# A change to a kernel

A Trainium2 kernel in Tile. Each change is traced through the code before it is run; then its result is given, and at the end why.

## The inputs

From the reference program:

~~~python
D_MODEL = 1024
BATCH = 1
SEQ = 512
DEPTH = 2
CHUNK = 64
N_EVEN = (DEPTH + 1) // 2
N_ODD = DEPTH // 2
D_FF = 2816
DEEPNORM_ALPHA = (2 * DEPTH) ** 0.25
DEEPNORM_BETA = (8 * DEPTH) ** -0.25
LN_EPS = 1e-5
NEG_INF = -1e30
ATT_HEAD_DIM = 64
ATT_WIDTH = 3 * D_MODEL // 4
ATT_HEADS = ATT_WIDTH // ATT_HEAD_DIM
N_PREV_CHUNKS = 8
N_BAND = N_PREV_CHUNKS + 1
REL_CLIP = 128
SSM_WIDTH = D_MODEL - ATT_WIDTH
SSM_GROUP = 16
SSM_GROUPS = SSM_WIDTH // SSM_GROUP
SSM_STATE = 64
DT_MIN = 1e-3
DT_MAX = 1e-1
POOL_WINDOWS = (2, 4, 8, 16)
POOL_WIDTH = D_MODEL // 2
POOL_GROUP = POOL_WIDTH // len(POOL_WINDOWS)
SGU_WIDTH = D_MODEL - POOL_WIDTH
SGU_CHUNK = 128
SGU_HEADS = 4
SGU_HEAD_DIM = SGU_WIDTH // SGU_HEADS
AB_IN = 3 * ATT_WIDTH + SSM_WIDTH
CD_IN = POOL_WIDTH + 2 * SGU_WIDTH
kernel_name = 'hybrid_chunk_causal_encoder'
_first_inputs = setup_inputs
_narrow_inputs = setup_inputs
~~~

The reference program's inputs, by name, type and shape:

~~~text
x: float32 [1, 512, 1024]
ln_g: float32 [2, 3, 1024]
ln_b: float32 [2, 3, 1024]
ffn_w_gate: float32 [2, 2, 1024, 2816]
ffn_w_up: float32 [2, 2, 1024, 2816]
ffn_w_down: float32 [2, 2, 2816, 1024]
ab_w_in: float32 [1, 1024, 2560]
ab_w_out: float32 [1, 1024, 1024]
att_rel_bias: float32 [1, 12, 257]
ssm_a_re: float32 [1, 16, 64]
ssm_a_im: float32 [1, 16, 64]
ssm_log_dt: float32 [1, 16]
ssm_b_re: float32 [1, 16, 64, 16]
ssm_b_im: float32 [1, 16, 64, 16]
ssm_c_re: float32 [1, 16, 16, 64]
ssm_c_im: float32 [1, 16, 16, 64]
ssm_d: float32 [1, 256]
ssm_w_glu: float32 [1, 256, 256]
ssm_b_glu: float32 [1, 256]
cd_w_in: float32 [1, 1024, 1536]
cd_w_out: float32 [1, 1024, 1024]
pool_w: float32 [1, 4, 128, 128]
pool_scale: float32 [1, 512]
sgu_ln_g: float32 [1, 512]
sgu_ln_b: float32 [1, 512]
sgu_w_s: float32 [1, 4, 128, 128]
sgu_b_s: float32 [1, 4, 128]
~~~

## The kernel

This version passes the check below. Parts that the changes do not touch are left out, as marked.

~~~python
import math
from contextlib import contextmanager
from functools import partial
import concourse.bass as bass
import concourse.tile as tile
from concourse import mybir
from concourse.masks import make_identity
from concourse._compat import with_exitstack
F32 = mybir.dt.float32
F32R = mybir.dt.float32r
I32 = mybir.dt.int32
AF = mybir.ActivationFunctionType
ALU = mybir.AluOpType
P = 128
SEQ = 512
D = 1024
NT = SEQ // P
NK = D // P
DFF = 2816
NF = DFF // P
HEADS = 12
NPAIR = HEADS // 2
AW = 768
G = 16
GH = 16
SCH = 8
NC = SEQ // SCH
ALPHA = float(4 ** 0.25)
EPS = 1e-5
RAW = 4
LATE = 3
NEG = -1e30
GELU_C = math.sqrt(2.0 / math.pi)
QSLOTS = 9
S5STEPS = (0, 4, 2, 1, 1, 1, 1)
NSLOTS = 14
MAGIC = 12582912.0
# ... lines 38 to 43 left out
class Trunk:
    def __init__(self, ctx, tc):
        self.tc = tc
        self.nc = tc.nc
        self.const = ctx.enter_context(tc.tile_pool(name="const", bufs=1))
        self.ident = self.const.tile([P, P], F32, name="ident")
        make_identity(self.nc, self.ident)
        self.cst = self.const.tile([P, 2], F32, name="cst")
        self.nc.gpsimd.memset(self.cst[:, 0:1], -0.5)
        self.nc.gpsimd.memset(self.cst[:, 1:2], -1.0 / D)
        self.xp = ctx.enter_context(tc.tile_pool(name="xp", bufs=1))
        self.xh = self.xp.tile([P, NK, SEQ], F32R, name="xh")
        self.xl = self.xp.tile([P, NK, SEQ], F32R, name="xl")
        self.w = ctx.enter_context(tc.tile_pool(name="w", bufs=5))
        self.sm = ctx.enter_context(tc.tile_pool(name="sm", bufs=4))
        self.ps = ctx.enter_context(tc.tile_pool(name="psum", bufs=8, space=bass.MemoryType.PSUM))
        self.pending = []
        self.got, self.coming = [], []
        self.dram = ctx.enter_context(tc.tile_pool(name="dram", bufs=1, space=bass.MemoryType.DRAM))
    @contextmanager
    def as_written(self, *engines):
        ins = self.nc.cur_bb.bb.instructions
        last = ins[-1]
        yield
        start = next(k for k in reversed(range(len(ins))) if ins[k] is last) + 1
        info = mybir.DependencyInfo(mybir.DependencyClass.NoSync, mybir.DependencyReason.DATA)
        for e in engines:
            todo = [i for i in ins[start:] if i.engine == e]
            for a, b in zip(todo, todo[1:]):
                self.tc.add_manual_dep(b, a.name, info, reason="as_written")
    def bank(self):
        return self.ps.tile([P, 512], F32, tag="ps", name="ps")
    def split(self, src, hi, lo, scale=1.0):
        nc = self.nc
        nc.scalar.activation(out=hi, in_=src, func=AF.Copy, scale=scale)
        if isinstance(scale, float) and scale == 1.0:
            nc.vector.tensor_tensor(out=lo, in0=src, in1=hi.bitcast(F32), op=ALU.subtract)
        else:
            nc.vector.scalar_tensor_tensor(out=lo, in0=src, scalar=scale, in1=hi.bitcast(F32),
                                           op0=ALU.mult, op1=ALU.subtract)
    def load(self, ap, shape):
        if self.got:
            return self.got.pop(0)
        return self.halves(self.fetch(ap, shape), shape)
    def fetch(self, ap, shape):
        raw = self.w.tile([P] + shape, F32, tag="raw", name="raw", bufs=RAW)
        self.nc.sync.dma_start(raw, ap)
        return raw
    def halves(self, raw, shape):
        hi = self.w.tile([P] + shape, F32R, tag="whi", name="whi")
        lo = self.w.tile([P] + shape, F32R, tag="wlo", name="wlo")
        self.split(raw, hi, lo)
        return hi, lo
    def load_next(self):
        if self.coming:
            self.got, got = [], self.got
            got.append(self.load(*self.coming.pop(0)))
            self.got = got
    def mm3(self, ps, ah, al, bh, bl, start, stop, onto=False):
        mm = partial(self.nc.tensor.matmul, skip_group_check=onto)
        mm(ps, ah, bh, start=start, stop=False)
        mm(ps, ah, bl, start=False, stop=False)
        mm(ps, al, bh, start=False, stop=stop)
    def to_xt(self, t, src):
        for h in range(2):
            p = self.bank()
            for j in range(4):
                k = 4 * h + j
                self.nc.tensor.transpose(p[:, j * P:(j + 1) * P], src[:, k * P:(k + 1) * P], self.ident)
            pv = p.rearrange("p (j c) -> p j c", j=4)
            self.split(pv, self.xh[:, 4 * h:4 * h + 4, t * P:(t + 1) * P],
                       self.xl[:, 4 * h:4 * h + 4, t * P:(t + 1) * P])
    def rstd(self, var, scale, eps):
        nc = self.nc
        v = self.sm.tile([P, 2], F32, name="rs")
        nc.gpsimd.tensor_scalar(out=v[:, 0:1], in0=var, scalar1=scale, scalar2=eps, op0=ALU.mult, op1=ALU.add)
        nc.gpsimd.tensor_tensor(out=v[:, 1:2], in0=v[:, 0:1], in1=self.cst[:, 0:1], op=ALU.pow)
        return v[:, 1:2]
    def ln_params(self, g_ap, b_ap):
        g = self.w.tile([P, D], F32, tag="raw", name="lng", bufs=RAW)
        b = self.w.tile([P, D], F32, tag="raw", name="lnb", bufs=RAW)
        self.nc.sync.dma_start(g, g_ap.partition_broadcast(P))
        self.nc.sync.dma_start(b, b_ap.partition_broadcast(P))
        return g, b
    def ln_tile(self, t, z, p0, p1, yscale, g, b, out=None, spill=None):
        s = self.sm.tile([P, 6], F32, name="st")
        for h, p in enumerate((p0, p1)):
            self.add_to(z[:, h * 512:(h + 1) * 512], p, yscale, s[:, h:h + 1])
        self.ln_rest(t, z, s, (p0, p1), g, b, out, spill)
    def add_to(self, zz, p, scale, total=None):
        self.nc.vector.scalar_tensor_tensor(out=zz, in0=p, scalar=scale, in1=zz, op0=ALU.mult, op1=ALU.add,
                                            **({} if total is None else {"accum_out": total}))
    def ln_rest(self, t, z, s, junk, g, b, out=None, spill=None):
        nc = self.nc
        nmu = s[:, 2:3]
        nc.vector.scalar_tensor_tensor(out=nmu, in0=s[:, 0:1], scalar=s[:, 1:2], in1=self.cst[:, 1:2],
                                       op0=ALU.add, op1=ALU.mult)
        for h, p in enumerate(junk):
            nc.scalar.activation(out=p, in_=z[:, h * 512:(h + 1) * 512], func=AF.Square, bias=nmu,
                                 accum_out=s[:, 3 + h:4 + h])
        n = self.w.tile([P, D], F32, tag="zf", name="zf", bufs=2)
        nc.vector.scalar_tensor_tensor(out=n, in0=z, scalar=nmu, in1=g, op0=ALU.add, op1=ALU.mult)
        nc.gpsimd.tensor_tensor(out=s[:, 5:6], in0=s[:, 3:4], in1=s[:, 4:5], op=ALU.add)
        rs = self.rstd(s[:, 5:6], 1.0 / D, EPS)
        if out is not None:
            for h in range(2):
                c = slice(h * 512, h * 512 + 512)
                nc.vector.scalar_tensor_tensor(out=n[:, c], in0=n[:, c], scalar=rs, in1=b[:, c], op0=ALU.mult, op1=ALU.add)
                nc.sync.dma_start(out[:, c], n[:, c])
            return
        nc.vector.scalar_tensor_tensor(out=n, in0=n, scalar=rs, in1=b, op0=ALU.mult, op1=ALU.add)
        def finish():
            self.to_xt(t, n)
            if spill is not None:
                nc.scalar.activation(out=n, in_=n, func=AF.Copy, scale=ALPHA)
                nc.sync.dma_start(spill[t], n)
            else:
                nc.scalar.activation(out=z, in_=n, func=AF.Copy, scale=ALPHA)
        self.pending.append(finish)
    def flush(self, keep=0):
        while len(self.pending) > keep:
            self.pending.pop(0)()
    def cols(self, bks, stat, a=0, b=SEQ):
        for k in range(NK):
            for bk, f in bks:
                hi, lo = stat(k, f)
                self.mm3(bk[:, a:b], hi, lo, self.xh[:, k, a:b], self.xl[:, k, a:b], k == 0, k == NK - 1)
    def load_x(self, x, xt):
        raw = []
        for t in range(NT):
            self.nc.sync.dma_start(xt[t], x[t * P:(t + 1) * P])
            if t < 2:
                raw.append(self.fetch(*self.coming[t]))
        with self.as_written(mybir.EngineType.Activation, mybir.EngineType.DVE):
            for t in range(2):
                self.to_xt(t, xt[t])
                self.got.append(self.halves(raw[t], self.coming[t][1]))
        for t in range(2, NT):
            self.pending.append(lambda t=t: self.to_xt(t, xt[t]))
    def ffn(self, xt, wg, wu, wd, g_ap, b_ap, out=None, spill=None, fetch=None, side=None, res=4):
        nc, tc = self.nc, self.tc
        with tc.tile_pool(name="act", bufs=1, reuse_waits="tile") as ap, \
                tc.tile_pool(name="at", bufs=2, reuse_waits="tile") as at:
            late = LATE if side is not None else 0
            early = NF - 2 * late
            act = [ap.tile([P, 2, SEQ], F32R, name=f"act{f}") for f in range(early)]
            steps = iter(())
            with self.as_written(*([mybir.EngineType.PE] if late else [])):
                for fg in range(NF // 2):
                    if fg == 1 and late:
                        steps = side([ap.tile([P, 2048], F32R if i == LATE - 1 else F32, tag=f"late{i}", name=f"side{i}")
# ... lines 195 to 198 left out
                    if 2 * fg >= early:
                        a = ap.tile([P, 2, 2, SEQ], F32R, tag=f"late{fg - early // 2}", name="actl")
# ... lines 201 to 217 left out
                    for f in range(2):
                        th = at.tile([P, SEQ], F32, name="th")
# ... lines 220 to 227 left out
            def down(F, t, hi, lo, hs=(0, 1)):
                for h in hs:
                    self.mm3(bk[t][h], act[F][:, 0, t * P:t * P + P], act[F][:, 1, t * P:t * P + P],
                             hi[:, h * 512:h * 512 + 512], lo[:, h * 512:h * 512 + 512],
                             F == 0, F == NF - 1)
            for F in range(NF - res):
                hi, lo = self.load(wd[F * P:F * P + P], [D])
                for t in range(NT):
                    down(F, t, hi, lo)
            kept = [self.load(wd[F * P:F * P + P], [D]) for F in range(NF - res, NF)]
            g, b = self.ln_params(g_ap, b_ap)
            for t in range(NT):
                for h in range(2):
                    for r in range(res):
                        down(NF - res + r, t, *kept[r], hs=(h,))
                    self.flush(1)
                if t >= NT - 2:
                    self.load_next()
                self.ln_tile(t, xt[t], bk[t][0], bk[t][1], 0.25, g, b,
                             None if out is None else out[t * P:(t + 1) * P], spill)
    def ffn7(self, xt, wg, wu, wd, g_ap, b_ap, out=None, fetch=None, groups=(4, 4), res=4):
        nc, tc = self.nc, self.tc
        tt = nc.vector.tensor_tensor
        wv = wd.rearrange("(j two p) d -> two p j d", two=2, p=P)
        b11, b12, b21, b22 = (wv[i][:, :, c:c + 512] for i in range(2) for c in (0, 512))
        first = [sum(groups[:i]) for i in range(len(groups) + 1)]
        n7 = first[-1]
        with tc.tile_pool(name="act", bufs=1, reuse_waits="tile") as ap, \
                tc.tile_pool(name="at", bufs=2, reuse_waits="tile") as at:
            slots = {}
            def slot():
                return ap.tile([P, 2, 7, 256], F32R, tag="sl", name="sl", bufs=max(groups))
            def up(fg):
                bk, jobs = {}, []
                for m, W in enumerate((wg, wu)):
                    Wv = W.rearrange("(k p) f -> p k f", p=P)
                    for f in range(2):
                        bk[m, f] = self.bank()
# ... lines 266 to 279 left out
                else:
                    hb = at.tile([P, 8, 256], F32, name="hb")
                for f in range(2):
                    th = at.tile([P, SEQ], F32, name="th")
# ... lines 284 to 300 left out
                self.split(hb[:, 0:7], sl[:, 0], sl[:, 1])
            def part(b, banks, js, w, start, stop, onto=False):
                hi, lo = w
                for i, j in enumerate(js):
                    for t in range(2):
                        c = slice(t * P, t * P + P)
                        self.mm3(banks[t], slots[j][:, 0, b, c], slots[j][:, 1, b, c], hi[:, i], lo[:, i],
                                 start and i == 0, stop and i == len(js) - 1, onto)
            def down(gi):
                js = list(range(first[gi], first[gi + 1]))
                units = [js[i:i + 2] for i in range(0, len(js), 2)]
                Y, Z, X, V = ([self.bank() for _ in range(2)] for _ in range(4))
                def take(banks, half, col, scale):
                    for t in range(2):
                        self.add_to(xt[2 * half + t][:, col * 512:col * 512 + 512], banks[t], scale)
                held = []
                for u in units:
                    shape, rows = [len(u), 512], slice(u[0], u[-1] + 1)
                    at_end = u is units[0], u is units[-1]
                    w11, w12 = (ap.tile([P] + shape, F32, tag=n, name=n, bufs=2) for n in ("b11", "b12"))
# ... lines 321 to 326 left out
                    t1 = self.w.tile([P] + shape, F32, tag="raw", name="raw", bufs=RAW)
# ... lines 328 to 360 left out
            def rest(F, t, hi, lo, hs=(0, 1)):
                for h in hs:
                    self.mm3(bk[t][h], slots[F][0][:, t * P:t * P + P], slots[F][1][:, t * P:t * P + P],
                             hi[:, h * 512:h * 512 + 512], lo[:, h * 512:h * 512 + 512],
                             F == 2 * n7, F == NF - 1)
# ... lines 366 to 372 left out
            for t in range(NT):
# ... lines 374 to 379 left out
                self.ln_tile(t, xt[t], bk[t][0], bk[t][1], 0.25, g, b,
                             None if out is None else out[t * P:(t + 1) * P])
    def out_proj(self, W, stat, order, get_z, g_ap, b_ap, spill=None):
        Wv = W.rearrange("(c p) d -> p c d", p=P)
        groups = [order[i:i + 2] for i in range(0, 8, 2)]
        res = {}
        ba = []
        def part(bk, t, c, h, hi, lo, i):
            sh, sl = stat[c]
            self.mm3(bk, sh[:, t * P:t * P + P], sl[:, t * P:t * P + P], hi, lo, i == 0, i == 7)
        def fetch(grp, h):
            raw = Wv[:, grp[0]:grp[1] + 1, h * 512:h * 512 + 512]
            return self.load(raw, [2, 512])
# ... lines 393 to 417 left out
    def gelu2(self, y, out, tmp):
        nc = self.nc
        nc.scalar.activation(out=tmp, in_=y, func=AF.Square)
        nc.vector.tensor_scalar(out=tmp, in0=tmp, scalar1=0.044715, scalar2=1.0, op0=ALU.mult, op1=ALU.add)
        nc.vector.tensor_tensor(out=tmp, in0=tmp, in1=y, op=ALU.mult)
        nc.scalar.activation(out=tmp, in_=tmp, func=AF.Tanh, scale=GELU_C)
        nc.vector.scalar_tensor_tensor(out=out, in0=tmp, scalar=1.0, in1=y, op0=ALU.add, op1=ALU.mult)
# ... lines 425 to 439 left out
    def s5_prepare(self, pk_ap, slots):
        nc = self.nc
        c = self.const
        self.mag8 = c.tile([P, G], F32, name="mag8")
        self.bg = c.tile([P, 2], F32, name="bglu")
        self.s5d = {n: self.dram.tile([P, G * P], F32, name="s5" + n) for n in ("bh", "bl", "ch", "cl", "th", "tl")}
        self.s5r = [self.dram.tile([P, G * NC], F32, name=f"s5r{i}") for i in range(2)]
        self.us_d = self.dram.tile([SEQ, G * GH], F32, name="us_d")
        tt, ts, stt = nc.vector.tensor_tensor, nc.vector.tensor_scalar, nc.vector.scalar_tensor_tensor
        free = [[t, 0] for t in slots[:-1]]
        def take(*shape):
            n = math.prod(shape)
            for f in free:
                if f[1] + n <= 2048:
                    v = f[0][:, f[1]:f[1] + n]
                    f[1] += n
                    names = "abc"[:len(shape)]
                    return v if len(shape) == 1 else v.rearrange(
                        f"p ({' '.join(names)}) -> p {' '.join(names)}", **dict(zip(names, shape)))
            raise ValueError("no room")
# ... lines 460 to 470 left out
        def unit(cn, sn):
            tt(out=t1, in0=cn, in1=cn, op=ALU.mult)
            tt(out=t2, in0=sn, in1=sn, op=ALU.mult)
            tt(out=t1, in0=t1, in1=t2, op=ALU.add)
            ts(out=t1, in0=t1, scalar1=-0.5, scalar2=1.5, op0=ALU.mult, op1=ALU.add)
            tt(out=cn, in0=cn, in1=t1, op=ALU.mult)
            tt(out=sn, in0=sn, in1=t1, op=ALU.mult)
# ... lines 478 to 492 left out
        def horner(out, coefs):
            ts(out=out, in0=x2, scalar1=coefs[0], scalar2=None, op0=ALU.mult)
            for cf in coefs[1:]:
                stt(out=out, in0=out, scalar=cf, in1=x2, op0=ALU.add, op1=ALU.mult)
# ... lines 497 to 506 left out
        PR = take(G, SCH + 1)
        PI = take(G, SCH + 1)
# ... lines 509 to 514 left out
        def double(R, I, lo, n, a, b):
            r0, i0 = R[:, :, lo:lo + n], I[:, :, lo:lo + n]
            k = lo + n - 1
            rn = R[:, :, k:k + 1].to_broadcast([P, R.shape[1], n])
            im = I[:, :, k:k + 1].to_broadcast([P, R.shape[1], n])
            a, b = a[:, :, 0:n], b[:, :, 0:n]
            tt(out=a, in0=r0, in1=rn, op=ALU.mult)
            tt(out=b, in0=i0, in1=im, op=ALU.mult)
            tt(out=R[:, :, lo + n:lo + 2 * n], in0=a, in1=b, op=ALU.subtract)
            tt(out=a, in0=r0, in1=im, op=ALU.mult)
            tt(out=b, in0=i0, in1=rn, op=ALU.mult)
            tt(out=I[:, :, lo + n:lo + 2 * n], in0=a, in1=b, op=ALU.add)
        for n in (1, 2, 4):
            double(PR, PI, 1, n, u, w)
        RR = take(G, SCH)
        RI = take(G, SCH)
# ... lines 531 to 551 left out
        V = take(G, GH)
        W = take(G, GH)
        X = take(G, GH)
# ... lines 555 to 573 left out
        for _ in range(3):
# ... lines 575 to 589 left out
        yield
        def keep(src, name, gc):
            i = nkeep[0] % 2
            nkeep[0] += 1
            h, l = (slots[-1][:, (2 * i + x) * 512:(2 * i + x + 1) * 512].rearrange("p (g n) -> p g n", g=4) for x in range(2))
            sh4 = [P, 4, P] if len(src.shape) == 3 else None
            hv, lv = (h, l) if sh4 else (x.rearrange("p g (t h) -> p g t h", h=GH) for x in (h, l))
            self.split(src, hv, lv)
            for x, nm in ((h, name + "h"), (l, name + "l")):
                nc.sync.dma_start(self.s5d[nm][:, gc * 512:(gc + 1) * 512],
                                  x.bitcast(F32).rearrange("p g n -> p (g n)"))
        for gc in range(4):
            gs = slice(4 * gc, 4 * gc + 4)
            def bc(x, y, n):
                return x[:, gs].unsqueeze(2).to_broadcast([P, 4, n, GH]), \
                    y[:, gs].unsqueeze(3).to_broadcast([P, 4, n, GH])
# ... lines 606 to 628 left out
    def mix_ab(self, W, Wout, rel, wglu, g_ap, b_ap, xspill, spill):
        nc, tc = self.nc, self.tc
        Wv = W.rearrange("(k p) f -> p k f", p=P)
        tt, ts, stt = nc.vector.tensor_tensor, nc.vector.tensor_scalar, nc.vector.scalar_tensor_tensor
        with tc.tile_pool(name="m1", bufs=1, reuse_waits="tile") as m1, \
                tc.tile_pool(name="m2", bufs=2, reuse_waits="tile") as m2:
            strips = []
            for i in range(2):
                s = m1.tile([P, 512], F32, name=f"strip{i}")
# ... lines 638 to 641 left out
            def ask(name, c0, n):
                weights[name] = [self.load(Wv[:, k:k + 1024 // n, c0:c0 + n], [1024 // n, n])
                                 for k in range(0, NK, 1024 // n)]
            def ask_qk(w, p):
                ask("qk"[w] + str(p), w * AW + p * P, P)
            def ask_v(r):
                ask(f"v{r}", 2 * AW + r * 256, 256)
            vt = {}
            def values(r, tiles):
                if 2 * r not in vt:
                    for p in (2 * r, 2 * r + 1):
                        vt[p] = m1.tile([P, NT, 4, 64], F32R, tag="vy", name=f"v{p}", bufs=6)
                for t in tiles:
                    bk = self.bank()
                    for k in range(NK):
                        hi, lo = weights[f"v{r}"][k // 4]
                        self.mm3(bk[:, 0:256], self.xh[:, k, t * P:t * P + P], self.xl[:, k, t * P:t * P + P],
                                 hi[:, k % 4], lo[:, k % 4], k == 0, k == NK - 1)
                        if k % 2 and k < NK - 1:
                            yield
                    for q in range(2):
                        src = bk[:, q * P:(q + 1) * P].rearrange("p (h d) -> p h d", h=2)
                        v = vt[r * 2 + q]
                        self.split(src, v[:, t, 0::3], v[:, t, 1:3])
                    yield
            def qk(p, out):
                for nm, sc in (("q", -0.125), ("k", 1.0)):
                    hi, lo = weights[nm + str(p)][0]
                    bk = self.bank()
                    for k in range(NK):
                        self.mm3(bk, hi[:, k], lo[:, k], self.xh[:, k], self.xl[:, k], k == 0, k == NK - 1)
                        if k < NK - 1:
                            yield
                    h = m2.tile([P, SEQ], F32R, tag=nm + "h", name=nm + "h")
                    l = m2.tile([P, SEQ], F32R, tag=nm + "l", name=nm + "l")
# ... lines 677 to 680 left out
            def strip(n):
                s = strips[n % 2]
                rp = m2.tile([P, 256], F32, tag="rp", name="rp", bufs=1)
                nc.sync.dma_start(rp, rel[:, n])
                ts(out=s[:, 256:448], in0=rp[:, 0:192], scalar1=rp[:, 0:1], scalar2=-1.0,
                   op0=ALU.subtract, op1=ALU.mult)
                ts(out=s[64:128, 448:512], in0=rp[64:128, 192:256], scalar1=rp[64:128, 0:1], scalar2=-1.0,
                   op0=ALU.subtract, op1=ALU.mult)
            def scores(p, q_h, q_l, k_h, k_l, pr):
                pr += [m2.tile([P, 1280], F32, tag="pr", name="pr") for _ in range(2)]
                sums = [self.sm.tile([P, 4], F32, name="sums") for _ in range(2)]
                mx = [self.sm.tile([P, 4], F32, name="mx") for _ in range(2)]
                for tiles in ((0, 1), (2,), (3,)):
                    banks = [self.bank() for _ in range(2)]
                    parts, o = [], 0
                    for i in tiles:
                        w = (i + 1) * P
                        parts.append((i, w, o))
                        for n, (a, b) in enumerate(((q_h, k_h), (q_l, k_h), (q_h, k_l))):
                            for h in range(2):
                                r = slice(64 * h, 64 * h + 64)
                                nc.tensor.matmul(banks[h][:, o:o + w], a[r, i * P:i * P + P], b[r, :w],
                                                 start=n == 0, stop=n == 2)
                        o += w
                    for h in range(2):
                        for i, w, o in parts:
                            bk = banks[h][:, o:o + w]
                            nc.vector.tensor_tensor_reduce(out=bk, in0=bk, in1=strips[h][:, 512 - w:512], scale=1.0,
                                                           scalar=3e38, op0=ALU.add, op1=ALU.min,
                                                           accum_out=mx[h][:, i:i + 1])
                        for i, w, o in parts:
                            nc.scalar.activation(out=pr[h][:, off[i]:off[i] + w], in_=banks[h][:, o:o + w], func=AF.Exp,
                                                 scale=-1.0, bias=mx[h][:, i:i + 1], accum_out=sums[h][:, i:i + 1])
                    yield
                    for h in range(2):
                        sm = sums[h][:, tiles[0]:tiles[-1] + 1]
                        nc.vector.reciprocal(out=sm, in_=sm)
                        for i in tiles:
                            pi = pr[h][:, off[i]:off[i] + (i + 1) * P]
                            nc.scalar.activation(out=pi, in_=pi, func=AF.Copy, scale=sums[h][:, i:i + 1])
                if p < NPAIR - 1:
                    for h in range(2):
                        strip(2 * p + 2 + h)
                for _ in range(NSLOTS - 11):
                    yield
            yf = [None]
            def weigh(n, pr):
                p, h = n // 2, n % 2
                if h == 0:
                    yf[0] = m1.tile([P, SEQ], F32, tag="yf", name="yf")
                tmp = m1.tile([P, SEQ], F32, tag="ytmp", name="ytmp")
                pv = self.bank()
                wait = []
                def product(parts, ph, pl):
                    for j, o, w in parts:
                        va = vt[p][:, j, 2 * h:2 * h + 2].rearrange("p a d -> p (a d)")
                        nc.tensor.matmul(pv[:, j * P:], va, ph[:, o:o + w], start=j == 0, stop=False)
                        nc.tensor.matmul(pv[:, j * P:], va, pl[:, o:o + w], start=False, stop=j == NT - 1)
                for parts in (((0, 0, 512),), ((1, 0, 384),), ((2, 0, 256), (3, 256, 128))):
                    if len(wait) == 2:
# ... lines 741 to 747 left out
                    ph = m2.tile([P, SEQ], F32R, tag="ph", name="ph")
                    pl = m2.tile([P, SEQ], F32R, tag="pl", name="pl")
# ... lines 750 to 758 left out
                if h == 1:
                    y = m1.tile([P, 2, SEQ], F32R, tag="vy", name=f"y{p}", bufs=6)
# ... lines 761 to 763 left out
            def s5_in(tiles):
                hl = weights["us"]
                for t in tiles:
                    bk = self.bank()
                    for k in range(NK):
                        hi, lo = hl[k // 4]
                        self.mm3(bk[:, 0:256], self.xh[:, k, t * P:t * P + P], self.xl[:, k, t * P:t * P + P],
                                 hi[:, k % 4], lo[:, k % 4], k == 0, k == NK - 1)
                    ut = m1.tile([P, 256], F32, tag="tg", name="ut", bufs=2)
                    nc.scalar.activation(out=ut, in_=bk[:, 0:256], func=AF.Copy)
                    nc.sync.dma_start(self.us_d[t * P:(t + 1) * P], ut)
            def s5_u(uh, ul):
                zt = self.w.tile([P, SCH, P], F32, tag="zf", name="zt", bufs=2)
                z = m1.tile([P, 8, SCH, GH], F32, tag="sz", name="sz")
# ... lines 778 to 792 left out
            def s5_s():
                sh = m1.tile([P, G, NC], F32R, tag="ssh", name="ssh")
                sl = m1.tile([P, G, NC], F32R, tag="ssl", name="ssl")
                for x in (sh, sl):
                    nc.gpsimd.memset(x.bitcast(F32)[:, :, 0:1], 0.0)
                return sh, sl
            def mats(name, gc, tags=None):
                out = []
                for i, x in enumerate("hl"):
                    if tags:
                        t = m1.tile([P, 4, P], F32R, tag=tags[i], name="st" + x)
                    else:
                        t = m2.tile([P, 4, P], F32R, tag="st" + x, name="st" + x)
                    nc.sync.dma_start(t.bitcast(F32).rearrange("p g n -> p (g n)"),
                                      self.s5d[name + x][:, gc * 512:(gc + 1) * 512])
                    out.append(t)
                return out
            def s5_state(j, uh, ul, sh, sl):
                gs = slice(8 * j, 8 * j + 8)
                rc = m1.tile([P, 512], F32, tag="rc", name="rc")
                rs = m1.tile([P, 512], F32, tag="rs", name="rs")
# ... lines 814 to 825 left out
                a, b, c = (m1.tile([P, 512], F32, tag="t" + x, name="t" + x) for x in "abc")
                yield
                top, bot = slice(0, 64), slice(64, 128)
                def rotate(src, out, tmp, op):
                    tt(out=out, in0=src, in1=rc, op=ALU.mult)
                    yield
                    tt(out=tmp[top], in0=src[bot], in1=rs[bot], op=ALU.mult)
                    yield
                    tt(out=tmp[bot], in0=src[top], in1=rs[top], op=ALU.mult)
                    yield
                    tt(out=out, in0=out, in1=tmp, op=op)
# ... lines 837 to 849 left out
            def ask_out(q, j):
                out_mats.append((mats("t", 2 * j + q), mats("c", 2 * j + q, (("ta", "tb"), ("rc", "rs"))[j])))
            def s5_out(q, uh, ul, sh, sl, z):
                y = m1.tile([P, 512], F32, tag="tg", name="y5", bufs=2)
                t = m1.tile([P, 512], F32, tag="tc", name="t5")
                for j in range(2):
                    (th, tl), (ch, cl) = out_mats.pop(0)
                    if q + j < 2:
                        ask_out(*((0, 1), (1, 0), (1, 1))[2 * q + j])
                    bk = self.bank()
                    for i in range(4):
                        g = 8 * j + 4 * q + i
                        o = bk[0:NC, i * P:(i + 1) * P]
                        self.mm3(o, uh[:, g], ul[:, g], th[:, i], tl[:, i], True, False)
                        self.mm3(o, sh[:, g], sl[:, g], ch[:, i], cl[:, i], False, True)
                        yield
                    nc.scalar.activation(out=y[j * NC:(j + 1) * NC], in_=bk[0:NC], func=AF.Copy)
                self.gelu2(y, y, t)
                zv = z[:, :, q * 64:(q + 1) * 64].rearrange("c t (g h) -> c g t h", h=GH)
                nc.scalar.activation(out=zv, in_=y.rearrange("c (g t h) -> c g t h", g=4, h=GH), func=AF.Copy)
                yield
            def s5_turn(z, gth, banks):
                for q in range(2):
                    bk = self.bank()
                    for t in range(4):
                        nc.tensor.transpose(bk[:, t * P:(t + 1) * P], z[:, 4 * q + t], self.ident)
                    src = bk.rearrange("p (t j c) -> p t j c", j=2, c=NC)
                    banks.append(src)
                    views = [x.rearrange("p j (c t) -> p t j c", t=SCH)[:, 4 * q:4 * q + 4] for x in gth]
                    self.split(src, *views)
                    yield
            def s5_glu(gh, gl, banks):
                hi, lo = weights["glu"]
                yh = m1.tile([P, 2, SEQ], F32R, tag="ssh", name="ybh")
                yl = m1.tile([P, 2, SEQ], F32R, tag="ssl", name="ybl")
                for j in range(2):
                    bk = self.bank()
                    for k in range(2):
                        self.mm3(bk, hi[:, k, j * P:(j + 1) * P], lo[:, k, j * P:(j + 1) * P], gh[:, k], gl[:, k],
                                 k == 0, k == 1)
                        if not k:
                            yield
                    th = m1.tile([P, 512], F32, tag="tg", name="th5", bufs=2)
                    nc.scalar.activation(out=th, in_=bk, func=AF.Tanh, scale=0.25, bias=self.bg[:, j:j + 1])
                    tv = th.rearrange("p (c t) -> p t c", t=SCH)
                    for q in range(2):
                        tq = tv[:, 4 * q:4 * q + 4]
                        stt(out=tq, in0=tq, scalar=1.0, in1=banks[q][:, :, j], op0=ALU.add, op1=ALU.mult)
                    self.split(th, yh[:, j], yl[:, j], 0.25)
                    stat[6 + j] = (yh[:, j], yl[:, j])
                    yield
            stat = [None] * 8
            def every(g):
                for _ in g:
                    pass
            ask_v(0)
            ask("us", 3 * AW, 256)
            every(values(0, (0, 1)))
            self.flush(1)
            s5_in((0, 1))
            self.flush()
            ask_qk(0, 0)
            s5_in((2, 3))
            ask_qk(1, 0)
            strip(0)
            strip(1)
            u = [m1.tile([P, G, NC], F32R, tag=t, name=t) for t in ("uh", "ul")]
            every(values(0, (2,)))
            cur = []
            su = s5_u(*u)
            next(su)
            ask_v(1)
            for i, _ in enumerate(qk(0, cur)):
                if i in (10, 12, 14):
                    next(su)
            every(values(0, (3,)))
            ask_qk(0, 1)
            def get_z(t):
                z = m2.tile([P, D], F32, tag="pr", name="z")
                nc.sync.dma_start(z, xspill[t])
                return z
            proj = self.out_proj(Wout, stat, [0, 1, 2, 3, 6, 7, 4, 5], get_z, g_ap, b_ap, spill)
            ss, ys, gth = [], [], []
            def others(p):
                if p == 0:
                    ss.extend(s5_s())
                    yield from s5_state(0, *u, *ss)
                    yield from values(1, (0, 1))
                if p == 1:
                    yield from s5_state(1, *u, *ss)
                    yield from values(1, (2, 3))
                    ask_out(0, 0)
                if p == 2:
                    ys.append(m1.tile([P, SCH, P], F32, tag="sz", name="sz"))
                    yield from s5_out(0, *u, *ss, ys[0])
                    yield from values(2, (0, 1))
                if p == 3:
                    yield from values(2, (2, 3))
                    yield from s5_out(1, *u, *ss, ys[0])
                if p == 4:
                    gth.extend(m1.tile([P, 2, SEQ], F32R, tag=t, name="g" + t) for t in ("uh", "ul"))
                    yield
                    banks = []
                    yield from s5_turn(ys[0], gth, banks)
                    yield
                    yield from s5_glu(*gth, banks)
                    next(proj)
                    yield
# ... lines 958 to 960 left out
            length = [23, 23, 17, 17, 9, 28]
            ahead = {(0, 1): (ask_qk, 1, 1)}
            for p in range(4):
                ahead[p, 6] = (ask_qk, 0, p + 2)
                ahead[p, 9] = (ask_qk, 1, p + 2)
            ahead[1, 11] = (ask_v, 2)
            def ask_glu():
                weights["glu"] = self.load(wglu.rearrange("(k p) f -> p k f", p=P), [2, 256])
            ahead[3, 10] = (ask_glu,)
            def pair(p, cur):
                pr = []
                yield from scores(p, *cur, pr)
                a, b = (weigh(2 * p + h, pr[h]) for h in range(2))
                for _ in range(3):
                    next(a)
                    yield
                for _ in range(2):
                    next(a)
                    next(b)
                    yield
                for _ in b:
                    yield
            with self.as_written(mybir.EngineType.PE):
                for p in range(NPAIR):
                    nxt = []
                    q = qk(p + 1, nxt) if p < NPAIR - 1 else iter(())
                    oth = others(p)
                    a, b, i = 0, 0, 0
                    for _ in pair(p, cur):
# ... lines 990 to 993 left out
                        while a < i * 16 / QSLOTS:
                            a += 1
                            next(q, None)
                        while b < i * length[p] / NSLOTS:
                            b += 1
                            next(oth, None)
# ... lines 1000 to 1003 left out
    def mix_cd(self, W, Wout, pool_w, pool_s, ln2, wsT, b_s, xt, g_ap, b_ap):
        nc, tc = self.nc, self.tc
        Wv = W.rearrange("(k p) f -> p k f", p=P)
        tt, ts, stt = nc.vector.tensor_tensor, nc.vector.tensor_scalar, nc.vector.scalar_tensor_tensor
        PAD = 16
        with tc.tile_pool(name="n1", bufs=1, reuse_waits="tile") as n1, \
                tc.tile_pool(name="n2", bufs=2, reuse_waits="tile") as n2:
            lgb = n1.tile([P, 2, 512], F32, name="lgb")
            nc.sync.dma_start(lgb, ln2.partition_broadcast(P))
            bsb = n1.tile([P, 4, P], F32, name="bsb")
            nc.sync.dma_start(bsb, b_s.partition_broadcast(P))
            psc = n1.tile([P, 4], F32, name="psc")
            nc.sync.dma_start(psc, pool_s)
            wsr = n1.tile([P, 4, P], F32, name="wsr")
            nc.sync.dma_start(wsr, wsT.rearrange("h s t -> s h t"))
            nc.gpsimd.affine_select(out=wsr, in_=wsr, pattern=[[0, 4], [1, P]], compare_op=ALU.is_ge, fill=0.0,
                                    base=0, channel_multiplier=-1)
            wsh = n1.tile([P, 4, P], F32R, name="wsh")
            wsl = n1.tile([P, 4, P], F32R, name="wsl")
            self.split(wsr, wsh, wsl)
            pwr = n1.tile([P, 4, P], F32, name="pwr")
            nc.sync.dma_start(pwr, pool_w.rearrange("g c d -> c g d"))
            pwh = n1.tile([P, 4, P], F32R, name="pwh")
            pwl = n1.tile([P, 4, P], F32R, name="pwl")
            self.split(pwr, pwh, pwl)
            inv = n1.tile([P, PAD], F32, name="inv")
            for i in range(PAD):
                nc.gpsimd.memset(inv[:, i:i + 1], 1.0 / (i + 1))
            pad = [n1.tile([P, PAD + SEQ], F32, name=f"pad{i}") for i in range(3)]
            for x in pad:
                nc.gpsimd.memset(x[:, 0:PAD], 0.0)
            wv = [self.load(Wv[:, kq * 2:kq * 2 + 2, 1024:1536], [2, 512]) for kq in range(4)]
            bks = [self.bank() for _ in range(NT)]
            for t in range(NT):
                if t >= 2:
                    self.flush(NT - 1 - t)
                for k in range(NK):
                    hi, lo = wv[k // 2]
                    self.mm3(bks[t], self.xh[:, k, t * P:t * P + P], self.xl[:, k, t * P:t * P + P],
                             hi[:, k % 2], lo[:, k % 2], k == 0, k == NK - 1)
            vh = [n1.tile([P, 512], F32R, name=f"vh{t}") for t in range(NT)]
            vl = [n1.tile([P, 512], F32R, name=f"vl{t}") for t in range(NT)]
            for t in range(NT):
                v = n2.tile([P, 512], F32, tag="v", name="v")
                tmp = n2.tile([P, 512], F32, tag="vt", name="vt")
                self.gelu2(bks[t], v, tmp)
                st = self.sm.tile([P, 6], F32, name="st1")
                mv = self.sm.tile([P, 2], F32, name="mv")
# ... lines 1052 to 1058 left out
            def cols(c0):
                hi, lo = self.load(Wv[:, :, c0:c0 + P], [NK, P])
                bk = self.bank()
                for k in range(NK):
                    self.mm3(bk, hi[:, k], lo[:, k], self.xh[:, k], self.xl[:, k], k == 0, k == NK - 1)
                return bk
            pooled, ug = {}, {}
            def pool_in(g, bk):
# ... lines 1067 to 1075 left out
                m = n2.tile([P, SEQ], F32, tag="pm", name="pm")
# ... lines 1077 to 1080 left out
                mh = n2.tile([P, SEQ], F32R, tag="mh", name="mh")
                ml = n2.tile([P, SEQ], F32R, tag="ml", name="ml")
                self.split(m, mh, ml)
                pooled[g] = (mh, ml)
            def result(i, src, scale):
                yh = n1.tile([P, SEQ], F32R, name=f"yh{i}")
                yl = n1.tile([P, SEQ], F32R, name=f"yl{i}")
                self.split(src, yh, yl, scale)
                stat.append((yh, yl))
            def pool_out(g):
                bk = self.bank()
                self.mm3(bk, pwh[:, g], pwl[:, g], *pooled[g], True, True)
                result(g, bk, psc[:, g:g + 1])
            def gate_in(h, bk):
                u = n2.tile([P, SEQ], F32, tag="v", name="u")
                tmp = n2.tile([P, SEQ], F32, tag="vt", name="vt")
                self.gelu2(bk, u, tmp)
                ug[h] = u
            def gate_out(h):
                sv = self.bank()
                for n in range(NT):
                    self.mm3(sv[:, n * P:(n + 1) * P], vh[n][:, h * P:(h + 1) * P], vl[n][:, h * P:(h + 1) * P],
                             wsh[:, h], wsl[:, h], True, True)
                svv = sv.rearrange("p (n t) -> p n t", n=NT)
                s = n2.tile([P, NT, P], F32, tag="pm", name="s")
                tt(out=s, in0=svv, in1=bsb[:, h].unsqueeze(1).to_broadcast([P, NT, P]), op=ALU.add)
                sf = s.rearrange("p n t -> p (n t)")
                tt(out=sf, in0=sf, in1=ug[h], op=ALU.mult)
                result(4 + h, sf, 0.5)
# ... lines 1110 to 1128 left out
def kernel_body(ctx, tc, x, ln_g, ln_b, wg, wu, wd, ab_in, ab_out, rel, s5pk, w_glu,
                      cd_in, cd_out, pool_w, pool_s, sgu_ln, wsT, b_s, out):
    k = Trunk(ctx, tc)
    s0 = [k.dram.tile([P, D], F32, name=f"s0_{t}") for t in range(NT)]
    s1 = [k.dram.tile([P, D], F32, name=f"s1_{t}") for t in range(NT)]
    def first(W, c0, n):
        Wv, w = W.rearrange("(k p) f -> p k f", p=P), 1024 // n
        k.coming = [(Wv[:, i * w:i * w + w, c0:c0 + n], [w, n]) for i in range(2)]
    with tc.tile_pool(name="xa", bufs=1, reuse_waits="tile") as xa:
        def x_tiles():
            pairs = [xa.tile([P, 2, D], F32, tag=f"x{i}", name=f"x{i}") for i in range(2)]
            return [pairs[t // 2][:, t % 2] for t in range(NT)]
        def x_again():
            xt = x_tiles()
            for t in range(NT):
                tc.nc.sync.dma_start(xt[t], x[t * P:(t + 1) * P])
                tc.nc.scalar.activation(out=xt[t], in_=xt[t], func=AF.Copy, scale=ALPHA)
            return xt
        def side(slots):
            return k.s5_prepare(s5pk, [xa.tile([P, 2048], F32, tag=f"x{i}", name=f"xs{i}") for i in range(2)] + slots)
# ... lines 1149 to 1154 left out
    with tc.tile_pool(name="xb", bufs=1, reuse_waits="tile") as xb:
        xt = [xb.tile([P, D], F32, name=f"xb{t}") for t in range(NT)]
        def x_back():
            for t in range(NT):
                tc.nc.sync.dma_start(xt[t], s1[t])
            return xt
# ... lines 1161 to 1167 left out
def _layout(i):
    import numpy as np
    idx = np.clip(128 + np.arange(P)[:, None] - np.arange(256)[None, :], -128, 128) + 128
    are, aim = (np.tile(i[n][0].T, (2, 1)) for n in ("ssm_a_re", "ssm_a_im"))
    ldt = np.tile(i["ssm_log_dt"][0][None, :], (P, 1))
    br, bi = (i[n][0].transpose(1, 0, 2).reshape(64, -1) for n in ("ssm_b_re", "ssm_b_im"))
    cr, ci = (i[n][0].transpose(2, 0, 1).reshape(64, -1) for n in ("ssm_c_re", "ssm_c_im"))
    dcol = np.tile(i["ssm_d"][0].reshape(G, GH).T, (SCH, 1))
# ... lines 1176 to 1189 left out
def kernel(**inputs):
# ... lines 1191 to 1197 left out
    for name, a in _layout({n: _np.asarray(v) for n, v in inputs.items()}).items():
        a = _np.ascontiguousarray(a)
        arrays[f"in_{name}_dram"] = a
        args.append(nc.dram_tensor(f"in_{name}_dram", a.shape, _mybir.dt.from_np(a.dtype), kind="ExternalInput").ap())
    args.append(nc.dram_tensor("out_0_dram", (SEQ, D), _mybir.dt.float32, kind="ExternalOutput").ap())
# ... lines 1203 to 1207 left out
~~~

## The check

Each version is built for the chip and then run in the instruction-level simulator with its race detector on. The run must end, and the outputs must be finite and agree with the reference within bounds. A version can fail by a data race, a semaphore race, a deadlock, NaN or inf, wrong values, a read of memory that it has not written, or a refusal by the build. The simulator fills memory that was never written with NaN and refuses most reads of bytes that still belong to an earlier tile. Tile gives a tile its slot at its first write; tiles of one tag take their slots in the order in which the code first writes them, while other ready work may be reordered; a deadlock over slots is found when the kernel is built.

## Change 1, to the kernel above

~~~diff
--- before.py
+++ after.py
@@ -125,15 +125,15 @@
         self.nc.sync.dma_start(g, g_ap.partition_broadcast(P))
         self.nc.sync.dma_start(b, b_ap.partition_broadcast(P))
         return g, b
-    def ln_tile(self, t, z, p0, p1, yscale, g, b, out=None, spill=None):
+    def ln_tile(self, t, z, p0, p1, yscale, g, b, out=None, spill=None, keep=False):
         s = self.sm.tile([P, 6], F32, name="st")
         for h, p in enumerate((p0, p1)):
             self.add_to(z[:, h * 512:(h + 1) * 512], p, yscale, s[:, h:h + 1])
-        self.ln_rest(t, z, s, (p0, p1), g, b, out, spill)
+        self.ln_rest(t, z, s, (p0, p1), g, b, out, spill, keep)
     def add_to(self, zz, p, scale, total=None):
         self.nc.vector.scalar_tensor_tensor(out=zz, in0=p, scalar=scale, in1=zz, op0=ALU.mult, op1=ALU.add,
                                             **({} if total is None else {"accum_out": total}))
-    def ln_rest(self, t, z, s, junk, g, b, out=None, spill=None):
+    def ln_rest(self, t, z, s, junk, g, b, out=None, spill=None, keep=False):
         nc = self.nc
         nmu = s[:, 2:3]
         nc.vector.scalar_tensor_tensor(out=nmu, in0=s[:, 0:1], scalar=s[:, 1:2], in1=self.cst[:, 1:2],
@@ -154,11 +154,10 @@
         nc.vector.scalar_tensor_tensor(out=n, in0=n, scalar=rs, in1=b, op0=ALU.mult, op1=ALU.add)
         def finish():
             self.to_xt(t, n)
+            to = n if spill is not None and not keep else z
+            nc.scalar.activation(out=to, in_=n, func=AF.Copy, scale=ALPHA)
             if spill is not None:
-                nc.scalar.activation(out=n, in_=n, func=AF.Copy, scale=ALPHA)
-                nc.sync.dma_start(spill[t], n)
-            else:
-                nc.scalar.activation(out=z, in_=n, func=AF.Copy, scale=ALPHA)
+                nc.sync.dma_start(spill[t], to)
         self.pending.append(finish)
     def flush(self, keep=0):
         while len(self.pending) > keep:
@@ -244,7 +243,7 @@
                 if t >= NT - 2:
                     self.load_next()
                 self.ln_tile(t, xt[t], bk[t][0], bk[t][1], 0.25, g, b,
-                             None if out is None else out[t * P:(t + 1) * P], spill)
+                             None if out is None else out[t * P:(t + 1) * P], spill, True)
     def ffn7(self, xt, wg, wu, wd, g_ap, b_ap, out=None, fetch=None, groups=(4, 4), res=4):
         nc, tc = self.nc, self.tc
         tt = nc.vector.tensor_tensor
@@ -678,10 +677,11 @@
                     out += [h, l]
                     yield
             off = [0, 128, 384, 768]
+            def ask_rp(p):
+                weights["rp"] = m1.tile([P, 2, 256], F32, tag="rp", name="rp")
+                nc.sync.dma_start(weights["rp"], rel[:, 2 * p:2 * p + 2])
             def strip(n):
-                s = strips[n % 2]
-                rp = m2.tile([P, 256], F32, tag="rp", name="rp", bufs=1)
-                nc.sync.dma_start(rp, rel[:, n])
+                s, rp = strips[n % 2], weights["rp"][:, n % 2]
                 ts(out=s[:, 256:448], in0=rp[:, 0:192], scalar1=rp[:, 0:1], scalar2=-1.0,
                    op0=ALU.subtract, op1=ALU.mult)
                 ts(out=s[64:128, 448:512], in0=rp[64:128, 192:256], scalar1=rp[64:128, 0:1], scalar2=-1.0,
@@ -721,6 +721,8 @@
                 if p < NPAIR - 1:
                     for h in range(2):
                         strip(2 * p + 2 + h)
+                    if p < NPAIR - 2:
+                        ask_rp(p + 2)
                 for _ in range(NSLOTS - 11):
                     yield
             yf = [None]
@@ -911,8 +913,10 @@
             ask_qk(0, 0)
             s5_in((2, 3))
             ask_qk(1, 0)
+            ask_rp(0)
             strip(0)
             strip(1)
+            ask_rp(1)
             u = [m1.tile([P, G, NC], F32R, tag=t, name=t) for t in ("uh", "ul")]
             every(values(0, (2,)))
             cur = []
@@ -942,23 +946,23 @@
                 if p == 2:
                     ys.append(m1.tile([P, SCH, P], F32, tag="sz", name="sz"))
                     yield from s5_out(0, *u, *ss, ys[0])
-                    yield from values(2, (0, 1))
+                    yield from s5_out(1, *u, *ss, ys[0])
+                    yield from values(2, (0,))
                 if p == 3:
-                    yield from values(2, (2, 3))
-                    yield from s5_out(1, *u, *ss, ys[0])
-                if p == 4:
+                    yield from values(2, (1,))
                     gth.extend(m1.tile([P, 2, SEQ], F32R, tag=t, name="g" + t) for t in ("uh", "ul"))
-                    yield
                     banks = []
                     yield from s5_turn(ys[0], gth, banks)
                     yield
                     yield from s5_glu(*gth, banks)
+                if p == 4:
+                    yield from values(2, (2, 3))
                     next(proj)
                     yield
                 if p == 5:
                     for _ in zip(range(28), proj):
                         yield
-            length = [23, 23, 17, 17, 9, 28]
+            length = [23, 23, 22, 11, 9, 28]
             ahead = {(0, 1): (ask_qk, 1, 1)}
             for p in range(4):
                 ahead[p, 6] = (ask_qk, 0, p + 2)
@@ -966,7 +970,7 @@
             ahead[1, 11] = (ask_v, 2)
             def ask_glu():
                 weights["glu"] = self.load(wglu.rearrange("(k p) f -> p k f", p=P), [2, 256])
-            ahead[3, 10] = (ask_glu,)
+            ahead[2, 12] = (ask_glu,)
             def pair(p, cur):
                 pr = []
                 yield from scores(p, *cur, pr)
@@ -1008,6 +1012,15 @@
         PAD = 16
         with tc.tile_pool(name="n1", bufs=1, reuse_waits="tile") as n1, \
                 tc.tile_pool(name="n2", bufs=2, reuse_waits="tile") as n2:
+            wv = [self.load(Wv[:, kq * 2:kq * 2 + 2, 1024:1536], [2, 512]) for kq in range(4)]
+            bks = [self.bank() for _ in range(NT)]
+            for t in range(NT):
+                if t >= 2:
+                    self.flush(NT - 1 - t)
+                for k in range(NK):
+                    hi, lo = wv[k // 2]
+                    self.mm3(bks[t], self.xh[:, k, t * P:t * P + P], self.xl[:, k, t * P:t * P + P],
+                             hi[:, k % 2], lo[:, k % 2], k == 0, k == NK - 1)
             lgb = n1.tile([P, 2, 512], F32, name="lgb")
             nc.sync.dma_start(lgb, ln2.partition_broadcast(P))
             bsb = n1.tile([P, 4, P], F32, name="bsb")
@@ -1032,15 +1045,6 @@
             pad = [n1.tile([P, PAD + SEQ], F32, name=f"pad{i}") for i in range(3)]
             for x in pad:
                 nc.gpsimd.memset(x[:, 0:PAD], 0.0)
-            wv = [self.load(Wv[:, kq * 2:kq * 2 + 2, 1024:1536], [2, 512]) for kq in range(4)]
-            bks = [self.bank() for _ in range(NT)]
-            for t in range(NT):
-                if t >= 2:
-                    self.flush(NT - 1 - t)
-                for k in range(NK):
-                    hi, lo = wv[k // 2]
-                    self.mm3(bks[t], self.xh[:, k, t * P:t * P + P], self.xl[:, k, t * P:t * P + P],
-                             hi[:, k % 2], lo[:, k % 2], k == 0, k == NK - 1)
             vh = [n1.tile([P, 512], F32R, name=f"vh{t}") for t in range(NT)]
             vl = [n1.tile([P, 512], F32R, name=f"vl{t}") for t in range(NT)]
             for t in range(NT):
~~~

### Trace

**Step 1. The hunks in order.**
- `ln_tile`/`ln_rest` gain `keep`. `finish` picks `to`, either `n` (tag "zf") or `z`, and spills from it.
- - `ffn` passes `keep=True`, so `to` is `z`, which there is `xt[t]`.
- `ask_rp` adds an m1 tile "rp" [P,2,256], replacing the m2 tile [P,256]. `strip` reads `weights["rp"][:, n % 2]`.
- `scores` and the preamble call `ask_rp`.
- `others`: `s5_out(1)` moves to p=2. `values(2, …)` is spread as tile 0 in p=2, tile 1 in p=3 and tiles 2, 3 in p=4. `s5_turn`/`s5_glu` move to p=3. `length` becomes [23,23,22,11,9,28].
- `ask_glu` moves to (2, 12).
- `mix_cd`: the `wv` loads and the four bank products move to the front.

**Step 2. `finish`.** `nc.scalar.activation(out=to, in_=n, …)` reads `n`, and the DMA reads the same `to`, so the values match on both branches. The ScalarE operands are F32 SBUF, which is legal. In `ffn`, `flush(1)` before each `ln_tile` leaves two finishes pending at the end (t=2 and 3). `mix_ab` runs them by `self.flush(1)` and `self.flush()`. They now write `xt[2]` and `xt[3]`, which live in pool "xa". Is "xa" still open there? The call of `mix_ab` is in lines left out, so this stays an open risk and nothing is charged to it.

**Step 3. The strip loads.** Does each strip find its pair's data?
- `ask_rp(0)` loads rows 0 and 1, and strips 0 and 1 read halves 0 and 1. Then comes `ask_rp(1)`.
- In `scores(0)`, strips 2 and 3 read the p=1 load, then `ask_rp(2)` follows.
- In `scores(3)`, strips 8 and 9 read load 4, then `ask_rp(5)` follows.
- In `scores(4)`, strips 10 and 11 read load 5, and `p < NPAIR - 2` is false.

With one slot, each load waits for the strips before it, which do not depend on it. `[:, 2 * p:2 * p + 2]` ends at 12 at most. This closes.

**Step 4. Space of "rp".** m1 gains 2048 bytes and m2 loses 1024. The total needs tiles in left-out lines, so it cannot be formed, and the growth is 1 KiB.

**Step 5. S5 order.** `ask_out(0, 0)` is traced at the end of p=1. `s5_out(0)` pops it and asks (0,1), then pops that and asks (1,0). `s5_out(1)` pops that and asks (1,1), then pops the last. The sequence is unchanged, only continuous. `z` is complete before `s5_turn` in p=3, since `others(2)` yields 9 + 9 + 4 = 22 times and `length[2]` is 22. The new `gth` tiles take tags "uh" and "ul" after the last reads of `u` in p=2. `weights["glu"]` is set at (2, 12), before p=3 uses it. `stat[6]` and `stat[7]` are set in p=3, before `next(proj)` in p=4. This closes.

**Step 6. Who writes `vt[4]` before pair 4 reads it?** `values(2, …)` creates `vt[4]` and `vt[5]`. Column t of each is written only by `self.split(src, v[:, t, 0::3], v[:, t, 1:3])`. Column 0 comes in p=2 and column 1 in p=3, where 4 + 2 + 1 + 4 = 11 steps match `length[3]`. Columns 2 and 3 are now written in `others(4)`. But `weigh` with n = 8 and 9 has `p = n // 2` = 4 and reads `vt[p][:, j, 2 * h:2 * h + 2]` for j = 0 to 3, during the same pair. The question is whether the writes come first in the code's order.

Yields of `values` per tile: `if k % 2 and k < NK - 1` gives k = 1, 3, 5, and one more follows the splits, so four.
- Tile 2: the splits run in the 4th `next(oth)`.
- Tile 3: the splits run in the 8th.

The ninth step is `next(proj)`, which agrees with `length[4]` = 9.

**Step 7. When does pair 4 reach j = 3?** `scores` yields once in each of three tile rounds, then `NSLOTS - 11` = 3 times, which is six.
- Trips 7, 8 and 9: one `next(a)` each.
- Trips 10 and 11: one `next(a)` and one `next(b)` each.
- After trip 11 only `b` is drawn.

So generator `a` (head 8) gets exactly five `next` calls, the last on trip 11. Part of `weigh` is left out, but whatever it holds, `a` is never resumed later. Its product for `((2, 0, 256), (3, 256, 128))`, without which `pv` lacks its stop, must be traced by trip 11.

**Step 8. How many `others` steps precede trip 11?** `a, b, i = 0, 0, 0`, then `while b < i * length[p] / NSLOTS` with 9/14 per slot. The increment of `i` is in left-out lines. Counting one per trip, the earliest case is `i` equal to the trip number inside the loop body:
- i = 1: 0.64, so 1 step.
- i = 6: 3.86, so 4 steps; tile 2 is split.
- i = 9: 5.79, so 6 steps.
- i = 10: 6.43, so 7 steps.
- i = 11: 7.07, so 8 steps; tile 3 is split.

The body of trip 11 runs after the pair generator's 11th `next`. When that `next` traces head 8's last product, only seven steps are done and `vt[4][:, 3]` has no write behind it. If `i` is raised after the loops instead, fewer steps are done. The old code ran tiles 2 and 3 in `others(3)`, a whole pair earlier.

**Step 9. What the machine does.** Tile derives dependencies from traced order. The read of column 3 has no earlier writer in that tile, so no wait on the split exists; the later split instead waits for the read. `with self.as_written(mybir.EngineType.PE)` also pins the PE order, so the product cannot slide behind the last tile 3 matmuls. Tag "vy" has six slots: v0 to v3, y0 and y1 fill them, and v4 then takes a slot that an earlier "vy" tile held. The moving product therefore reads stationary columns still holding the earlier tile's bytes. The simulator refuses that on every schedule.

**Step 10. `mix_cd`.** `self.load` consumes `got` in the same order, since no `load` stood among the moved setup lines. `flush(1)` and `flush(0)` run at t = 2 and 3, before those tiles' matmuls read `xh`. The setup tiles are read only after the block in the printed lines. This closes.

**Step 11. Weighing.** Step 2 leaves a possible lifetime problem in lines left out. Step 8 is certain from printed counts: pair 4 reads column 3 of `vt[4]` before `others(4)` writes it. The forecast is a read of another tile's bytes.

Verdict before the run: it reads memory that it has not written, or goes out of bounds (chance of passing: 5 in 100).

### Result

The version read memory that it had not written, or went out of bounds.

~~~text
RuntimeError: Attempt to read data for sbuf tensor v4_4512 (id: 472) accessed memory that's potentially conflicting with
  - v1_3070 (line 652, id: 289)
~~~

## Trying a fix

Steps 6 to 9 found it: `v4` still holds bytes of `v1`, another "vy" tile, where head 8 reads tile 3 before its split. Tiles 2 and 3 must be traced in pair 3, with eight bare steps left in `others(4)`, so that `next(proj)` keeps its place.

~~~diff
--- before.py
+++ after.py
@@ -956,6 +956,8 @@
                     yield
                     yield from s5_glu(*gth, banks)
+                    yield from values(2, (2, 3))
                 if p == 4:
-                    yield from values(2, (2, 3))
+                    for _ in range(8):
+                        yield
                     next(proj)
                     yield
@@ -963,5 +965,5 @@
                     for _ in zip(range(28), proj):
                         yield
-            length = [23, 23, 22, 11, 9, 28]
+            length = [23, 23, 22, 19, 9, 28]
             ahead = {(0, 1): (ask_qk, 1, 1)}
             for p in range(4):
~~~

`others(3)` now has 4 + 2 + 1 + 4 + 8 = 19 steps, matching `length[3]`, so all columns of `v4` and `v5` are written before pair 4. `next(proj)` stays the ninth step of `others(4)`. The weights of `v2` end their life earlier, and the two banks of `s5_turn` are done before tiles 2 and 3 start. The remaining risks are a slot deadlock with the denser pair 3 and a fault hidden later, such as in `mix_cd`. A pass is likely. Chance of passing: 84 in 100.

The patched version passed the check.

The run confirms that writing tiles 2 and 3 in pair 3 ends the refused read; the patched version was not run on a chip. The patch cures the fault but gives up the overlap of those products with pair 4, whose eight bare steps trace nothing. "must be traced in pair 3" is too strong: any place before the reads would do, such as pair 2, or pair 4 itself if the steps are drawn early enough. That all 19 steps finish in pair 3 rests on left-out lines.

## Why change 1 failed

The check's description gives the refusal of bytes that still belong to an earlier tile. The missing wait follows from how Tile tracks accesses: a dependency follows traced order, so a read traced before its write gets no wait on that write. By the code, nothing would order the split before the matmul on a chip, so it would multiply the earlier tile's stale data: harm, though not run there. Before the change, `yield from values(2, (2, 3))` in `p == 3` traced these splits before the reads of pair 4.

The trace in hindsight. The forecast was right, and steps 6 to 9 decided it. Step 11 overstates when it calls step 8 "certain from printed counts": step 8 rested on left-out lines for the increment of `i`. The message names `v4` and an earlier "vy" tile, which fits, but prints neither a head nor a column. Step 2's open doubt about pool "xa" is settled for the simulator: the patched version keeps that change to `finish` and passes.

To carry over. When interleaved generators are regrouped, count the steps by which each slice of a tile is written against the trip on which its consumer is traced. A producer moved into its consumer's own pair may be traced after the read and get no wait.
